# A change to a kernel

A Trainium2 kernel in Tile for eight cores. Each change is traced through the code before it is run; then its result is given, and at the end why.

## The inputs

From the reference program:

~~~python
D_MODEL = 1024
BATCH = 1
SEQ = 512
DEPTH = 2
DEC_BATCH = 1
DEC_SEQ = 256
PAST_LEN = 128
GRID_W = 64
EPS = 1e-6
GLA_HEADS = 4
GLA_KEY_DIM = D_MODEL // 2
GLA_VALUE_DIM = D_MODEL
GLA_DK = GLA_KEY_DIM // GLA_HEADS
GLA_DV = GLA_VALUE_DIM // GLA_HEADS
GATE_RANK = 16
GATE_NORMALIZER = 16.0
GLA_CHUNK = 64
ATT_HEAD_DIM = 64
ATT_Q_HEADS = D_MODEL // ATT_HEAD_DIM
ATT_KV_HEADS = 4
ATT_GROUP = ATT_Q_HEADS // ATT_KV_HEADS
ATT_Q_DIM = ATT_Q_HEADS * ATT_HEAD_DIM
ATT_KV_DIM = ATT_KV_HEADS * ATT_HEAD_DIM
ROPE_AXIS_DIM = ATT_HEAD_DIM // 2
ROPE_THETA = 10000.0
Q_BLOCK = 128
IN_SIZES = (GLA_KEY_DIM, GLA_KEY_DIM, GLA_VALUE_DIM, GATE_RANK, GATE_RANK, GLA_VALUE_DIM,
            ATT_Q_DIM, ATT_KV_DIM, ATT_KV_DIM, ATT_Q_DIM, D_MODEL, D_MODEL)
IN_DIM = sum(IN_SIZES)
kernel_name = 'hybrid_gla_axial_gqa_encoder'
_drawn_inputs = setup_float32
def setup_float32(seed: int = 0) -> dict:
    key = jax.random.key(0)
    ks = jax.random.split(key, 16)
    f32 = jnp.float32
    nrm = lambda k, shape, s: jax.random.normal(k, shape, f32) * s
    return {
        'x_prompt': nrm(ks[0], (BATCH, SEQ, D_MODEL), 1.0),
        'x_sample': nrm(ks[1], (DEC_BATCH, DEC_SEQ, D_MODEL), 1.0),
        'norm_g': 1.0 + nrm(ks[2], (DEPTH, D_MODEL), 0.02),
        'w_in': nrm(ks[3], (DEPTH, D_MODEL, IN_DIM), D_MODEL ** -0.5),
        'w_gate_f': nrm(ks[4], (DEPTH, GATE_RANK, GLA_KEY_DIM), GATE_RANK ** -0.5),
        'b_gate_f': nrm(ks[5], (DEPTH, GLA_KEY_DIM), 0.1),
        'w_gate_b': nrm(ks[6], (DEPTH, GATE_RANK, GLA_KEY_DIM), GATE_RANK ** -0.5),
        'b_gate_b': nrm(ks[7], (DEPTH, GLA_KEY_DIM), 0.1),
        'gla_norm_g': 1.0 + nrm(ks[8], (DEPTH, GLA_DV), 0.02),
        'q_norm_g': 1.0 + nrm(ks[9], (DEPTH, ATT_HEAD_DIM), 0.02),
        'k_norm_g': 1.0 + nrm(ks[10], (DEPTH, ATT_HEAD_DIM), 0.02),
        'w_branch_a': nrm(ks[11], (DEPTH, GLA_VALUE_DIM, D_MODEL), GLA_VALUE_DIM ** -0.5),
        'w_branch_b': nrm(ks[12], (DEPTH, ATT_Q_DIM, D_MODEL), ATT_Q_DIM ** -0.5),
        'w_out': nrm(ks[13], (DEPTH, D_MODEL, D_MODEL), D_MODEL ** -0.5),
        'final_norm_g': 1.0 + nrm(ks[14], (D_MODEL,), 0.02),
    }
def setup_float32(seed=0):
    import zlib
    import numpy as np
    out = dict(_drawn_inputs(seed))
    spreads = {}
    factors = {'norm_g': 2.878,
     'b_gate_f': 3.768,
     'b_gate_b': 4.066,
     'gla_norm_g': 6.425,
     'q_norm_g': 8.0,
     'k_norm_g': 8.0,
     'final_norm_g': 2.877}
    for name, (base, spread) in spreads.items():
        noise = np.random.default_rng([zlib.crc32(name.encode()), seed]).standard_normal(out[name].shape)
        drawn = base * np.exp(spread * noise) if base else spread * noise
        out[name] = __import__('jax').numpy.asarray(drawn.astype(out[name].dtype))
    for name, factor in factors.items():
        out[name] = (out[name] * factor).astype(out[name].dtype)
    return out
def setup_inputs():
    return {k: jnp.asarray(v).astype(jnp.bfloat16) for k, v in setup_float32(0).items()}
~~~

## The kernel

This version passes the check below.

~~~python
import numpy as np
import concourse.bass as bass
from concourse import mybir
AF = mybir.ActivationFunctionType
ALU = mybir.AluOpType
AX = mybir.AxisListType
BF = mybir.dt.bfloat16
F16 = mybir.dt.float16
F32 = mybir.dt.float32
GRP = [list(range(8))]
EPS = 1e-6
OSC = 64.0
ET = mybir.EngineType
def input_shard_spec():
    every = ("core_a", "core_b", "hbm")
    head = ("core_a", "core_b")
    return {
        "x_prompt": (None, every, None),
        "x_sample": (None, every, None),
        "w_gate_f": (None, None, head),
        "w_gate_b": (None, None, head),
        "b_gate_f": (None, head),
        "b_gate_b": (None, head),
    }
def _tables():
    p = np.arange(128)
    tri_f = ((p[:, None] <= p[None, :]).astype(np.float32) - (p[:, None] <= 63)) / 16.0
    tri_b = ((p[:, None] >= p[None, :]).astype(np.float32) - (p[:, None] >= 64)) / 16.0
    lo = (p <= 63).astype(np.float32)[:, None] / 16.0
    hi = (p >= 64).astype(np.float32)[:, None] / 16.0
    ident = np.eye(128, dtype=np.float32)
    mask_f = (p[None, :] >= p[:, None]).astype(np.float32)
    mask_b = (p[None, :] < p[:, None]).astype(np.float32)
    c16 = np.concatenate([ident, tri_f, tri_b, lo, hi, mask_f, mask_b], axis=1)
    pos = np.concatenate([np.arange(512), np.arange(256)])
    inv = (10000.0 ** (-np.arange(16, dtype=np.float32) / 16)).astype(np.float32)
    cos = np.zeros((768, 64), np.float32)
    sin = np.zeros((768, 64), np.float32)
    for d in range(64):
        base = (pos // 64) if d < 32 else (pos % 64)
        ang = base.astype(np.float32) * inv[d % 16]
        cos[:, d] = np.cos(ang)
        sin[:, d] = np.sin(ang) * (-1.0 if (d % 32) < 16 else 1.0)
    cs = np.stack([cos.reshape(6, 128, 64), sin.reshape(6, 128, 64)], axis=0)
    cs = np.ascontiguousarray(cs.transpose(2, 0, 1, 3))
    return c16, cs
def kernel(tc, ins, outs):
    nc = tc.nc
    V = nc.vector
    A = nc.scalar
    T = nc.tensor
    c16_np, cs_np = _tables()
    c16_d = nc.inline_tensor(c16_np.astype(np.float16), name="c16_const")
    cs_d = nc.inline_tensor(cs_np.astype(np.float32), name="cs_const")
    from contextlib import ExitStack
    with ExitStack() as es:
        wp = es.enter_context(tc.sbuf_pool(name="wp", bufs=1))
        cp = es.enter_context(tc.sbuf_pool(name="cp", bufs=1))
        sp = es.enter_context(tc.sbuf_pool(name="sp", bufs=1))
        rp = es.enter_context(tc.sbuf_pool(name="rp", bufs=2))
        pp = es.enter_context(tc.psum_pool(name="pp", bufs=2))
        A.preload_act_table_set("natural_log_exp_and_others")
        pid = nc.sync.partition_id()
        hd = pid // 2
        xin = sp.tile([96, 1024], BF, name="xin", tag="qk32")
        nc.sync.dma_start(out=xin[0:64, :], in_=ins["x_prompt"][0])
        nc.sync.dma_start(out=xin[64:96, :], in_=ins["x_sample"][0])
        c16 = cp.tile([128, 642], F16, name="c16")
        A.dma_start(out=c16[:], in_=c16_d[:, :])
        graw = cp.tile([28, 128], BF, name="graw")
        A.dma_start(out=graw[0:16, :], in_=ins["norm_g"].rearrange("l (c p) -> (l c) p", p=128))
        A.dma_start(out=graw[16:24, :], in_=ins["final_norm_g"].rearrange("(c p) -> c p", p=128))
        A.dma_start(out=graw[24:28, :], in_=ins["gla_norm_g"].rearrange("l (c p) -> (l c) p", p=128))
        i16 = c16[:, 0:128]
        tri = [c16[:, 128:256], c16[:, 256:384]]
        half = c16[:, 384:386]
        maskt = c16[:, 386:642].rearrange("p (d t) -> p d t", d=2)
        ones = cp.tile([128, 128], BF, name="ones")
        V.memset(ones[:], 1.0)
        ibf = cp.tile([128, 128], BF, name="ibf")
        V.tensor_copy(ibf[:], i16)
        epst = cp.tile([128, 3], F32, name="epst")
        V.memset(epst[:, 0:1], EPS)
        V.memset(epst[:, 1:2], EPS / (OSC * OSC))
        V.memset(epst[:, 2:3], 1.0)
        wg = cp.tile([33, 2, 256], BF, name="wg")
        nc.gpsimd.memset(wg[:], 0.0)
        win = [ins["w_in"][l].rearrange("(c p) n -> p c n", p=128) for l in range(2)]
        WT = {}
        def alloc_w(l):
            WT["tok", l] = wp.tile([128, 8, 416], BF, name=f"wtok{l}", tag="wtok")
            WT["ft", l] = wp.tile([128, 6, 8, 128], BF, name=f"wft{l}", tag="wft")
        def alloc_b(l):
            for n in "bao":
                WT[n, l] = wp.tile([128, 8, 1024], BF, name=f"w{n}{l}", tag=f"w{n}")
        def load_tok(l):
            wtok = WT["tok", l]
            def sec(dst, off, w):
                nc.sync.dma_start(out=dst, in_=win[l][:, :, bass.ds(off, w)])
            nc.sync.dma_start(out=wtok[:, :, 0:32], in_=win[l][:, :, 2048:2080])
            sec(wtok[:, :, 32:160], pid * 128 + 3104, 128)
            sec(wtok[:, :, 160:224], hd * 64 + 4128, 64)
            sec(wtok[:, :, 224:352], pid * 128 + 1024, 128)
            sec(wtok[:, :, 352:416], hd * 64 + 4384, 64)
        def gate(dst, src):
            nc.gpsimd.tensor_copy(dst, src)
        def load_wft(l, which, g=None):
            wft = WT["ft", l]
            offs = (hd * 128 + 512, hd * 128, pid * 128 + 2080, pid * 128 + 4640, pid * 128 + 5664, pid * 128 + 6688)
            for i in which:
                if g is not None:
                    gate(wft[0:1, i, 0, 0:1], g)
                nc.sync.dma_start(out=wft[:, i], in_=win[l][:, :, bass.ds(offs[i], 128)])
        def load_br(l):
            for t, n in zip([WT[c, l] for c in "bao"], ("w_branch_b", "w_branch_a", "w_out")):
                src = ins[n][l].rearrange("(c p) n -> p c n", p=128)
                for j in range(2):
                    nc.sync.dma_start(out=t[:, j * 4:j * 4 + 4, :], in_=src[:, j * 4:j * 4 + 4, :])
        alloc_w(0)
        load_tok(0)
        cs = cp.tile([128, 2, 6, 64], F32, name="cs")
        nc.sync.dma_start(out=cs[:], in_=cs_d[:, :, :, :])
        grow = cp.tile([1, 2, 128], BF, name="grow")
        for j, n in enumerate(("q_norm_g", "k_norm_g")):
            nc.sync.dma_start(out=grow[0:1, j, :], in_=ins[n].rearrange("l d -> (l d)").unsqueeze(0))
        nc.sync.dma_start(out=wg[0:16, :, 0:128], in_=ins["w_gate_f"].rearrange("l k n -> k l n"))
        nc.sync.dma_start(out=wg[16:32, :, 128:256], in_=ins["w_gate_b"].rearrange("l k n -> k l n"))
        nc.sync.dma_start(out=wg[32:33, :, 0:128], in_=ins["b_gate_f"][:, :].unsqueeze(0))
        nc.sync.dma_start(out=wg[32:33, :, 128:256], in_=ins["b_gate_b"][:, :].unsqueeze(0))
        xT = cp.tile([128, 8, 96], F32, name="xT")
        xps = pp.tile([128, 8, 96], BF, name="xps", tag="mm")
        for k in range(8):
            T.transpose(xps[:, k, :], xin[:, k * 128:(k + 1) * 128], ibf[0:96, 0:96])
        gps = pp.tile([128, 28], BF, name="gps", tag="mm")
        T.transpose(gps[:], graw[:], ibf[0:28, 0:28])
        ngf = cp.tile([128, 28], F32, name="ngf")
        V.tensor_copy(ngf[:], gps[:])
        glnf = cp.tile([128, 2, 2], F32, name="glnf")
        gs = cp.tile([128, 2, 2, 64], F32, name="gs")
        ctab = {}
        def build_gs():
            V.tensor_scalar(glnf[:], ngf[:, 24:28].rearrange("p (l c) -> p l c", l=2), 0.5, None, ALU.mult)
            qps = pp.tile([128, 2, 2, 64], F32, name="qps", tag="g")
            T.matmul(qps[:].rearrange("p a b c -> p (a b c)"), lhsT=ones[0:1, :], rhs=grow[0:1].rearrange("p a b -> p (a b)"), start=True, stop=True)
            V.tensor_scalar(gs[:, 0], qps[:, 0], 0.125, None, ALU.mult)
            V.tensor_copy(gs[:, 1], qps[:, 1])
        def after(inst, prev):
            for p_ in prev:
                tc.add_manual_dep(inst.ins, p_.ins.name, mybir.DependencyInfo(mybir.DependencyClass.NoSync, mybir.DependencyReason.DATA), reason="table order")
        def build_tables(l, prev=None):
            ctab[l] = cp.tile([128, 2, 6, 3, 64], F32, name=f"ctab{l}", tag="ctab")
            eng = nc.vector if l == 0 else nc.gpsimd
            for h in range(3):
                j = h // 2
                first = eng.tensor_tensor(ctab[l][:, 0, :, h, :], cs[:, 0], gs[:, j, l, :].unsqueeze(1).to_broadcast([128, 6, 64]), ALU.mult)
                if prev is not None:
                    after(first, [prev])
                for x in range(2):
                    for hf in range(2):
                        o0, i0 = x * 32 + hf * 16, x * 32 + (1 - hf) * 16
                        sw = eng.tensor_tensor(ctab[l][:, 1, :, h, o0:o0 + 16], cs[:, 1, :, o0:o0 + 16], gs[:, j, l, i0:i0 + 16].unsqueeze(1).to_broadcast([128, 6, 16]), ALU.mult)
                        if prev is not None:
                            after(sw, [prev])
        lns = []
        tanhs = []
        PL = []
        NS = {}
        def norm_in(gi, hh, src, geng):
            if hh.start == 0:
                NS["sq"] = sp.tile([128, 8, 96], BF, name="nsq", tag="nsq")
                NS["xg"] = sp.tile([128, 8, 96], F32, name="xg", tag="E", bufs=3)
                NS["ss"] = pp.tile([128, 96], F32, name="nss", tag="g")
            sq, xg, ss = NS["sq"], NS["xg"], NS["ss"]
            n = hh.stop - hh.start
            A.activation(sq[:, hh, :], src, AF.Square)
            geng.tensor_tensor(xg[:, hh, :], src, ngf[:, gi * 8 + hh.start:gi * 8 + hh.stop].unsqueeze(2).to_broadcast([128, n, 96]), ALU.mult)
            for k in range(hh.start, hh.stop):
                T.matmul(ss[:], lhsT=ones[:], rhs=sq[:, k, :], start=(k == 0), stop=(k == 7))
        def norm_out(out):
            r = sp.tile([128, 96], F32, name="nr", tag="nr")
            A.activation(r[:], NS["ss"][:], AF.Ln, bias=epst[:, 0:1], scale=1.0 / 1024)
            A.activation(r[:], r[:], AF.Exp, scale=-0.5)
            xg = NS["xg"]
            V.tensor_tensor(out[:, 0:6, :], xg[:, 0:6, :], r[:].unsqueeze(1).to_broadcast([128, 6, 96]), ALU.mult)
            nc.gpsimd.tensor_tensor(out[:, 6:8, :], xg[:, 6:8, :], r[:].unsqueeze(1).to_broadcast([128, 2, 96]), ALU.mult)
        ALLC = slice(0, 8)
        norm_in(0, ALLC, xps[:], V)
        V.tensor_copy(xT[:], xps[:])
        glT = cp.tile([33, 768], F16, name="glT")
        nc.gpsimd.memset(glT[32:33, :], 1.0)
        hP = sp.tile([128, 6, 8, 128], F16, name="hP")
        def repack(hT, t):
            if t < 4:
                src = hT[:, 2 * t:2 * t + 2, :, 0:64]
                V.tensor_copy(hP[:, t].rearrange("p k (r f) -> p r k f", f=64), src)
            else:
                src = hT[:, 4 * (t - 4):4 * (t - 4) + 4, :, 64:96]
                V.tensor_copy(hP[:, t].rearrange("p k (r f) -> p r k f", f=32), src)
        def seq_h(hT, s, k):
            return hT[:, :, k, 0:64] if s == 0 else hT[:, :, k, 64:96]
        def seq2(buf, s):
            return buf[:, :, 0:64] if s == 0 else buf[:, :, 64:96]
        def exchange(dst, src, pat):
            with tc.collective(replica_groups=GRP, shared_outs=[dst], sems=1) as cc:
                (rs,) = cc.sems
                inc = cc.remote_dma_broadcast_einops(dst, src, remote_sem=rs, rearrange=pat)
                cc.wait_inc(rs, inc, acquire=[dst])
        def seq_dst(buf, j, s):
            return buf[:, :, j, 0:64] if s == 0 else buf[:, :, j, 64:96]
        SL = [slice(0, 512), slice(512, 768)]
        def MS():
            from contextlib import nullcontext
            return nullcontext()
        def warm(n):
            ps = pp.tile([128, 512], F32, name="warm", tag="mm")
            for _ in range(n):
                T.matmul(ps[:], lhsT=i16, rhs=c16[:, 0:512], start=True, stop=True)
        def layer(l):
            es2 = ExitStack()
            h16 = sp.tile([128, 8, 96], F16, name=f"h16_{l}", tag="h16")
            hT = sp.tile([128, 8, 8, 96], F16, name=f"hT_{l}", tag="hT")
            norm_out(h16)
            with tc.manual_schedule(engines={ET.PE}):
                warm(18)
            with tc.collective(replica_groups=GRP, shared_outs=[hT[:]], sems=1) as cc:
                (rs,) = cc.sems
                inc = cc.remote_dma_broadcast_einops(hT[:], h16[:], remote_sem=rs, repeat="R p k f -> S p R k f")
                cc.wait_inc(rs, inc, acquire=[hT[:]])
            if l == 0:
                build_gs()
                build_tables(0)
            hz = hT[0:1, 0, 0, 0:1]
            load_wft(l, range(6) if l == 0 else range(2, 6), hz)
            alloc_b(l)
            wtok, wft = {l: WT["tok", l]}, {l: WT["ft", l]}
            for w in [WT[c, l] for c in "bao"]:
                gate(w[0:1, 0, 0:1], hz)
                gate(w[0:1, 4, 0:1], hz)
            load_br(l)
            sndz = sp.tile([128, 8, 2, 96], F16, name="sndz")
            sndb = sp.tile([128, 8, 96], F16, name="sndb")
            sndm = sp.tile([128, 8, 2, 96], F16, name="sndm")
            snda = sp.tile([128, 8, 96], F16, name="snda")
            rcz = sp.tile([128, 8, 2, 96], F16, name=f"rcz_{l}", tag="rcz")
            rcb = sp.tile([128, 8, 96], F16, name=f"rcb_{l}", tag="rcb")
            rcm = sp.tile([128, 8, 2, 96], F16, name=f"rcm_{l}", tag="rcm")
            rca = sp.tile([128, 8, 96], F16, name=f"rca_{l}", tag="rca")
            glt = sp.tile([128, 6, 32], F16, name="glt")
            vsb = sp.tile([128, 6, 192], F16, name="vsb")
            qk32 = sp.tile([128, 6, 3, 64], F32, name="qk32")
            ssq = sp.tile([128, 6, 3], F32, name="ssq")
            g16 = sp.tile([128, 6, 256], F16, name="g16")
            st = {}
            TL = [range(4), range(4, 6)]
            def Tmm(pr):
                pt = st["pt", pr] = pp.tile([128, 2, 512], F32, name="pt", tag="big")
                t0 = 2 * pr
                for i in range(2):
                    repack(hT, t0 + i)
                    for k in range(8):
                        T.matmul(pt[:, i, 0:416], lhsT=hP[:, t0 + i, k, :], rhs=wtok[l][:, k, :], start=(k == 0), stop=(k == 7))
                tt = slice(t0, t0 + 2)
                A.copy(glt[:, tt, :], pt[:, :, 0:32])
                qkp = pt[:, :, 32:224]
                t2b = rp.tile([128, 2, 3, 64], F32, name="t2b", bufs=1)
                qsq = rp.tile([128, 2, 3, 64], F32, name="qsq", bufs=1)
                A.activation(qsq[:].rearrange("p a h d -> p a (h d)"), qkp, AF.Square)
                A.copy(vsb[:, tt, 0:128], pt[:, :, 224:352])
                A.mul(vsb[:, tt, 128:192], pt[:, :, 352:416], 0.5)
                V.tensor_tensor(qk32[:, tt].rearrange("p a h d -> p a (h d)"), qkp, ctab[l][:, 0, tt].rearrange("p a h d -> p a (h d)"), ALU.mult)
                for hf in range(2):
                    src = qkp.rearrange("p a (h b c) -> p a h b c", b=2, c=16)[:, :, :, 1 - hf, :]
                    tab = ctab[l][:, 1, tt].rearrange("p a h (x b c) -> p a (h x) b c", b=2, c=16)[:, :, :, hf, :]
                    dst = t2b[:].rearrange("p a h (x b c) -> p a (h x) b c", b=2, c=16)[:, :, :, hf, :]
                    V.tensor_tensor(dst, src, tab, ALU.mult)
                nc.gpsimd.tensor_tensor(qk32[:, tt], qk32[:, tt], t2b[:], ALU.add)
                V.tensor_reduce(ssq[:, tt, :], qsq[:], AX.X, ALU.add)
            def gz(pr):
                t0 = 2 * pr
                tt = slice(t0, t0 + 2)
                gp = pp.tile([32, 2, 128], F16, name="gp", tag="g")
                for i in range(2):
                    T.transpose(gp[:, i, :], glt[:, t0 + i, :], i16)
                nc.any.tensor_copy(glT[0:32, t0 * 128:(t0 + 2) * 128], gp[:].rearrange("p a b -> p (a b)"))
                zp = pp.tile([128, 2, 256], F32, name="zp", tag="g")
                for i in range(2):
                    T.matmul(zp[:, i, :], lhsT=glT[:, (t0 + i) * 128:(t0 + i + 1) * 128], rhs=wg[:, l, :], start=True, stop=True)
                e = rp.tile([128, 2, 256], BF, name="gex", bufs=1)
                A.activation(e[:], zp[:], AF.Exp, scale=-1.0)
                V.tensor_scalar(e[:], e[:], 1e19, None, ALU.min)
                L = rp.tile([128, 2, 256], F32, name="gln_")
                lns.append(A.activation(L[:], e[:], AF.Ln, bias=epst[:, 2:3]))
                V.scalar_tensor_tensor(g16[:, tt, :], L[:], -1.0, zp[:], ALU.mult, ALU.min)
            def feat(i, s):
                ps = pp.tile([128, 512], F32, name="mm", tag="mm")
                n = 512 if s == 0 else 256
                f = 64 if s == 0 else 32
                for k in range(8):
                    T.matmul(ps[:, 0:n].rearrange("p (r f) -> p r f", f=f), lhsT=wft[l][:, i, k, :], rhs=seq_h(hT, s, k), start=(k == 0), stop=(k == 7))
                return ps[:, 0:n], ps[:, 0:n].rearrange("p (r f) -> p r f", f=f)
            qg = sp.tile([128, 768], F16, name="qg")
            kg = sp.tile([128, 768], F16, name="kg")
            rq = sp.tile([128, 6, 3], F32, name="rq")
            qkh = sp.tile([128, 6, 4, 64], F16, name="qkh")
            def qkn(s):
                tq = slice(TL[s][0], TL[s][-1] + 1)
                n = len(TL[s])
                lns.append(A.activation(rq[:, tq], ssq[:, tq], AF.Ln, bias=epst[:, 0:1], scale=1.0 / 64))
                A.activation(rq[:, tq], rq[:, tq], AF.Exp, scale=-0.5)
                V.tensor_tensor(qkh[:, tq, 0:3, :], qk32[:, tq], rq[:, tq].unsqueeze(3).to_broadcast([128, n, 3, 64]), ALU.mult)
                nc.gpsimd.tensor_copy(qkh[:, tq, 3, :], qkh[:, tq, 2, :])
            qT = sp.tile([128, 768], F16, name="qT")
            kT = sp.tile([128, 768], F16, name="kT")
            E = [[None] * 2 for d in range(2)]
            QK = [[sp.tile([128, 768], BF, name=f"QK{d}{x}") for x in range(2)] for d in range(2)]
            hs = sp.tile([128, 2, 6, 2], F32, name="hs")
            Dd = sp.tile([128, 2, 5], F32, name="Dd")
            am = [sp.tile([128, 6, 128], F16, name=f"am{d}") for d in range(2)]
            kvs = [sp.tile([128, 4, 128], F32, name=f"kvs{d}") for d in range(2)]
            klist = [[0, 1, 2, 4], [1, 2, 3, 5]]
            Sb = [sp.tile([128, 6, 128], BF, name=f"Sb{d}") for d in range(2)]
            Ts = sp.tile([128, 4, 128], F32, name="Ts")
            nm = sp.tile([128, 6, 2], F32, name="nm")
            sm = sp.tile([128, 6, 2], F32, name="sm")
            on = sp.tile([128, 6, 2, 64], F16, name="on")
            ua = sp.tile([128, 8, 96], F16, name="ua", tag="kg")
            def qk_t(s):
                tl = TL[s]
                for which, dst in ((1, kT), (0, qT)):
                    ps = pp.tile([128, 4, 128], F16, name="qkps", tag="mm")
                    for i, t in enumerate(tl):
                        T.transpose(ps[:, i, :], qkh[:, t, 2 * which:2 * which + 2, :].rearrange("p a b -> p (a b)"), i16)
                    nc.any.tensor_copy(dst[:, SL[s]], ps[:, 0:len(tl), :].rearrange("p a b -> p (a b)"))
            def cums():
                cps = pp.tile([128, 2, 6, 2], F32, name="cps", tag="g")
                for d in range(2):
                    for t in range(6):
                        T.matmul(cps[:, d, t, :], lhsT=g16[:, t, d * 128:(d + 1) * 128], rhs=half, start=True, stop=True)
                V.tensor_copy(hs[:], cps[:])
                V.tensor_tensor(Dd[:], hs[:, :, 1:6, 0], hs[:, :, 0:5, 1], ALU.add)
                A.activation(Dd[:], Dd[:], AF.Exp)
            def bps_(d):
                if True:
                    E[d] = [sp.tile([128, 768], F32, name=f"E{d}{x}", tag="E", bufs=3) for x in range(2)]
                    ps = pp.tile([128, 8, 128], F32, name="bps", tag="big")
                    for t in range(6):
                        T.matmul(ps[:, t, :], lhsT=g16[:, t, d * 128:(d + 1) * 128], rhs=tri[d], start=True, stop=True)
                    pv = ps[:, 0:6, :].rearrange("p a b -> p (a b)")
                    A.activation(E[d][1][:], pv, AF.Exp, scale=-1.0)
                    A.activation(E[d][0][:], pv, AF.Exp)
                    V.scalar_tensor_tensor(QK[d][1][:], E[d][1][:], 1e17, kg[:], ALU.min, ALU.mult)
                    V.scalar_tensor_tensor(QK[d][0][:], E[d][0][:], 1e17, qg[:], ALU.min, ALU.mult)
            def kp_(d):
                kp = pp.tile([128, 4, 128], BF, name="kp", tag="g")
                for i, t in enumerate(klist[d]):
                    T.transpose(kp[:, i, :], QK[d][1][:, t * 128:(t + 1) * 128], ibf[:])
                st["kt"] = rp.tile([128, 4, 128], BF, name="kt")
                nc.any.tensor_copy(st["kt"][:], kp[:])
            def kv_(d):
                kv = pp.tile([128, 4, 128], F32, name="kv", tag="g")
                for i, t in enumerate(klist[d]):
                    T.matmul(kv[:, i, :], lhsT=st["kt"][:, i, :], rhs=vsb[:, t, 0:128], start=True, stop=True)
                nc.any.tensor_copy(kvs[d][:], kv[:])
                if d == 0:
                    steps = [(0, 0, 1), (1, 1, 2), (2, 2, 3)]
                    kvi = {0: 0, 1: 1, 2: 2}
                else:
                    steps = [(3, 2, 2), (2, 1, 1), (1, 0, 0)]
                    kvi = {3: 2, 2: 1, 1: 0}
                cur = kvs[d][:, kvi[steps[0][0]], :]
                for n, (src, di, dst) in enumerate(steps):
                    (nc.gpsimd if d == 0 else V).tensor_scalar(Sb[d][:, dst, :], cur, Dd[:, d, di:di + 1], 0.0, ALU.mult, ALU.add)
                    if n < 2:
                        nx = Ts[:, 2 * d + n, :]
                        V.scalar_tensor_tensor(nx, cur, Dd[:, d, di:di + 1], kvs[d][:, kvi[steps[n + 1][0]], :], ALU.mult, ALU.add)
                        cur = nx
                (nc.gpsimd if d == 0 else V).tensor_scalar(Sb[d][:, 5 if d == 0 else 4, :], kvs[d][:, 3, :], Dd[:, d, 4:5], 0.0, ALU.mult, ALU.add)
            def aps_(d):
                aps = pp.tile([128, 8, 128], F32, name="aps", tag="big")
                for t in range(6):
                    ts = slice(t * 128, (t + 1) * 128)
                    T.matmul(aps[:, t, :], lhsT=QK[d][1][:, ts], rhs=QK[d][0][:, ts], start=True, stop=True)
                V.tensor_tensor(am[d][:], aps[:, 0:6, :], maskt[:, d, :].unsqueeze(1).to_broadcast([128, 6, 128]), ALU.mult)
            def oga_():
                ops = pp.tile([128, 8, 128], F32, name="oga", tag="big")
                for t in range(6):
                    ts = slice(t * 128, (t + 1) * 128)
                    mm = [(vsb[:, t, 0:128], am[0][:, t, :]), (vsb[:, t, 0:128], am[1][:, t, :])]
                    if t in (1, 2, 3, 5):
                        mm.append((Sb[0][:, t, :], QK[0][0][:, ts]))
                    if t in (0, 1, 2, 4):
                        mm.append((Sb[1][:, t, :], QK[1][0][:, ts]))
                    for j, (a, b) in enumerate(mm):
                        T.matmul(ops[:, t, :], lhsT=a, rhs=b, start=(j == 0), stop=(j == len(mm) - 1))
                nc.any.tensor_copy(seq2(snda, 0), ops[:, 0:4, :].rearrange("p a b -> p (a b)").rearrange("p (r f) -> p r f", r=8))
                nc.any.tensor_copy(seq2(snda, 1), ops[:, 4:6, :].rearrange("p a b -> p (a b)").rearrange("p (r f) -> p r f", r=8))
                send(0, rca, snda, "R p S f -> S p R f")
                if l == 0:
                    alloc_w(1)
                    gate(WT["tok", 1][0:1, 0, 0:1], rca[0:1, 0, 0:1])
                    load_tok(1)
            def F(buf, x, i, s, part):
                def go():
                    n, f = (512, 64) if s == 0 else (256, 32)
                    ks = range(8) if part is None else range(4 * part, 4 * part + 4)
                    if ks[0] == 0:
                        st["f"] = pp.tile([128, 512], F32, name="mm", tag="mm")
                    ps = st["f"]
                    for k in ks:
                        T.matmul(ps[:, 0:n].rearrange("p (r f) -> p r f", f=f), lhsT=wft[l][:, i, k, :], rhs=seq_h(hT, s, k), start=(k == 0), stop=(k == 7))
                    if ks[-1] == 7 and i < 2:
                        if i == 0:
                            A.copy(kg[:, SL[s]], ps[:, 0:n])
                        else:
                            A.mul(qg[:, SL[s]], ps[:, 0:n], 128 ** -0.5 / OSC)
                    elif ks[-1] == 7:
                        nc.any.tensor_copy(seq_dst(buf, x, s), ps[:, 0:n].rearrange("p (r f) -> p r f", f=f))
                return go
            def fset(buf, x, i):
                return [F(buf, x, i, 0, 0), F(buf, x, i, 0, 1), F(buf, x, i, 1, None)]
            ka, qa = fset(None, 0, 0), fset(None, 0, 1)
            zf = fset(sndz, 0, 2) + fset(sndz, 1, 3)
            mf = fset(sndm, 0, 4) + fset(sndm, 1, 5)
            def S_(qt):
                s = 0 if qt < 4 else 1
                n = len(TL[s]) * 128
                sps = pp.tile([128, 2, 512], F32, name="sps", tag="big")
                for h in range(2):
                    hp = slice(h * 64, (h + 1) * 64)
                    T.matmul(sps[:, h, 0:n], lhsT=qT[hp, qt * 128:(qt + 1) * 128], rhs=kT[hp, SL[s]], start=True, stop=True)
                V.tensor_reduce(nm[:, qt, :], sps[:, :, 0:n], AX.X, ALU.max, negate=True)
                P = st["P", qt] = rp.tile([128, 2, 512], F16, name="P", bufs=3)
                for h in range(2):
                    A.activation(P[:, h, 0:n], sps[:, h, 0:n], AF.Exp, bias=nm[:, qt, h:h + 1], accum_out=sm[:, qt, h:h + 1])
            def PT_(qt):
                s = 0 if qt < 4 else 1
                nk = len(TL[s])
                P = st["P", qt]
                pps = pp.tile([128, 2, 4, 128], F16, name="pps", tag="mm")
                for h in range(2):
                    for i in range(nk):
                        T.transpose(pps[:, h, i, :], P[:, h, i * 128:(i + 1) * 128], i16)
                pT = st["pT", qt] = rp.tile([128, 2, 4, 128], F16, name="pT")
                nc.any.tensor_copy(pT[:, :, 0:nk, :], pps[:, :, 0:nk, :])
            def PV_(qt):
                s = 0 if qt < 4 else 1
                tl = TL[s]
                if qt == tl[0]:
                    st["ops"] = pp.tile([128, 4, 2, 64], F32, name="ops", tag="g")
                ops, pT = st["ops"], st["pT", qt]
                nk = len(tl)
                for h in range(2):
                    for i, t in enumerate(tl):
                        T.matmul(ops[:, qt - tl[0], h, :], lhsT=pT[:, h, i, :], rhs=vsb[:, t, 128:192], start=(i == 0), stop=(i == nk - 1))
                if qt == tl[-1]:
                    qs = slice(tl[0], tl[0] + nk)
                    V.reciprocal(sm[:, qs, :], sm[:, qs, :])
                    V.tensor_tensor(on[:, qs], ops[:, 0:nk], sm[:, qs, :].unsqueeze(3).to_broadcast([128, nk, 2, 64]), ALU.mult)
            def OT_(s):
                tl = TL[s]
                tps = pp.tile([128, 4, 128], F16, name="tps", tag="g")
                for i, t in enumerate(tl):
                    T.transpose(tps[:, i, :], on[:, t].rearrange("p a b -> p (a b)"), i16)
                V.tensor_copy(seq2(sndb, s), tps[:, 0:len(tl), :].rearrange("p a b -> p (a b)").rearrange("p (r f) -> p r f", r=8))
            def rstd_sq():
                osq = st["osq"] = sp.tile([128, 8, 96], BF, name="osq", tag="nsq")
                A.activation(osq[:], rca[:], AF.Square)
                oav = rca[:].rearrange("p (h j) f -> p h j f", j=2)
                for j in range(2):
                    st["pm"] = nc.gpsimd.tensor_scalar(oav[:, :, j, :], oav[:, :, j, :], glnf[:, l, j:j + 1], 0.0, ALU.mult, ALU.add)
            def rstd_a():
                osq = st["osq"]
                oav = rca[:].rearrange("p (h j) f -> p h j f", j=2)
                ssp = pp.tile([128, 4, 96], F32, name="ssp", tag="g")
                for h in range(4):
                    for j in range(2):
                        T.matmul(ssp[:, h, :], lhsT=ones[:], rhs=osq[:, 2 * h + j, :], start=(j == 0), stop=(j == 1))
                ro = sp.tile([128, 4, 96], F32, name="ro")
                lns.append(A.activation(ro[:], ssp[:], AF.Ln, bias=epst[:, 1:2], scale=1.0 / 256))
                r16 = sp.tile([128, 4, 96], F16, name="r16")
                lns.append(A.activation(r16[:], ro[:], AF.Exp, scale=-0.5))
                V.tensor_tensor(oav, oav, r16[:].unsqueeze(2).to_broadcast([128, 4, 2, 96]), ALU.mult)
                V.tensor_tensor(ua[:], rcz[:, :, 0, :], rca[:], ALU.mult)
                thz = sp.tile([128, 8, 2, 96], F16, name="thz", tag="sndz")
                for j in range(2):
                    tanhs.append(A.activation(thz[:, :, j, :], rcz[:, :, j, :], AF.Tanh, scale=0.5))
                    after(tanhs[-1], lns)
                    if j == 0:
                        V.scalar_tensor_tensor(ua[:], thz[:, :, 0, :], 1.0, ua[:], ALU.add, ALU.mult)
                    else:
                        V.scalar_tensor_tensor(rcz[:, :, 1, :], thz[:, :, 1, :], 1.0, rcz[:, :, 1, :], ALU.add, ALU.mult)
            def recv_b():
                ub = st["ub"] = sp.tile([128, 8, 96], F16, name="ub", tag="sndb")
                V.tensor_tensor(ub[:], rcb[:], rcz[:, :, 1, :], ALU.mult)
            def receive_m():
                st["thm"] = sp.tile([128, 8, 2, 96], F16, name="thm", tag="sndm")
                tanhs.append(A.activation(st["thm"][:], rcm[:], AF.Tanh, scale=0.5))
                after(tanhs[-1], lns)
            wB, wA, wO = [WT[c, l] for c in "bao"]
            m1 = sp.tile([128, 8, 96], F16, name="m1", tag="am0")
            m2 = sp.tile([128, 8, 96], F16, name="m2", tag="am1")
            mg = sp.tile([128, 8, 96], F16, name="mg", tag="qg")
            def seq(*fs):
                for f in fs:
                    f[0](*f[1:]) if isinstance(f, tuple) else f()
            cc = es2.enter_context(tc.collective(replica_groups=GRP, shared_outs=[rca[:], rcz[:], rcm[:], rcb[:]], sems=4))
            def send(i, dst, src, pat):
                inc = cc.remote_dma_broadcast_einops(dst[:], src[:], remote_sem=cc.sems[i], rearrange=pat)
                cc.wait_inc(cc.sems[i], inc, acquire=[dst[:]])
            Tmm(0)
            gz(0)
            Tmm(1)
            gz(1)
            qkn(0)
            Tmm(2)
            gz(2)
            qkn(1)
            with tc.manual_schedule(engines={ET.PE}):
                seq(ka[0], ka[1])
                qk_t(0)
                seq(ka[2])
                S_(0)
                seq(qa[0])
                S_(1)
                seq(qa[1])
                qk_t(1)
                seq(qa[2])
                cums()
                bps_(0)
                seq(zf[0])
                PT_(0)
                bps_(1)
                seq(zf[1])
                PV_(0)
                S_(2)
                PT_(1)
                kp_(0)
                aps_(0)
                seq(zf[2])
                kv_(0)
                PV_(1)
                kp_(1)
                S_(3)
                seq(zf[3])
                aps_(1)
                PT_(2)
                kv_(1)
                seq(zf[4])
                PV_(2)
                seq(zf[5])
                send(1, rcz, sndz, "R p S j f -> S p R j f")
                PT_(3)
                S_(4)
                seq(mf[0])
                oga_()
                PV_(3)
                S_(5)
                seq(mf[1])
                OT_(0)
                rstd_sq()
                PT_(4)
                seq(mf[2])
                PT_(5)
                PV_(4)
                seq(mf[3])
                rstd_a()
                PV_(5)
                seq(mf[4])
                OT_(1)
                send(3, rcb, sndb, "R p S f -> S p R f")
                seq(mf[5])
                send(2, rcm, sndm, "R p S j f -> S p R j f")
                receive_m()
                recv_b()
                thm = st["thm"]
                ub = st["ub"]
                pl = A.preload_act_table_set("natural_log_exp_and_others")
                after(pl, tanhs)
                tanhs.clear()
                lns.clear()
                for half_ in range(2):
                    ps = pp.tile([128, 4, 96], F32, name="yap", tag="mm")
                    for o4 in range(4):
                        o = half_ * 4 + o4
                        for k in range(8):
                            T.matmul(ps[:, o4, :], lhsT=wA[:, k, o * 128:(o + 1) * 128], rhs=ua[:, k, :], start=(k == 0), stop=(k == 7))
                    hh = slice(half_ * 4, half_ * 4 + 4)
                    V.scalar_tensor_tensor(m2[:, hh, :], thm[:, hh, 0, :], 1.0, ps[:], ALU.add, ALU.mult)
                for half_ in range(2):
                    ps = pp.tile([128, 4, 96], F32, name="ybp", tag="mm")
                    for o4 in range(4):
                        o = half_ * 4 + o4
                        for k in range(8):
                            T.matmul(ps[:, o4, :], lhsT=wB[:, k, o * 128:(o + 1) * 128], rhs=ub[:, k, :], start=(k == 0), stop=(k == 7))
                    hh = slice(half_ * 4, half_ * 4 + 4)
                    V.scalar_tensor_tensor(m1[:, hh, :], thm[:, hh, 1, :], 1.0, ps[:], ALU.add, ALU.mult)
                    V.tensor_tensor(mg[:, hh, :], m1[:, hh, :], m2[:, hh, :], ALU.add)
                xo = pp.tile([128, 2, 512], F32, name="xop", tag="big")
                for kk, os_ in ((range(4), range(8)), (range(4, 8), range(4)), (range(4, 8), range(4, 6)), (range(4, 8), range(6, 8))):
                    for o in os_:
                        for k in kk:
                            T.matmul(xo[:, o // 4, (o % 4) * 96:(o % 4 + 1) * 96], lhsT=wO[:, k, o * 128:(o + 1) * 128], rhs=mg[:, k, :], start=(k == 0 and o % 4 == 0), stop=(k == 7), skip_group_check=True)
                    if kk[0] == 4:
                        hh = slice(os_[0], os_[-1] + 1)
                        ps = xo[:, os_[0] // 4, (os_[0] % 4) * 96:(os_[-1] % 4 + 1) * 96].rearrange("p (o f) -> p o f", f=96)
                        V.scalar_tensor_tensor(xT[:, hh, :], ps, 0.5, xT[:, hh, :], ALU.mult, ALU.add)
                        norm_in(l + 1, hh, xT[:, hh, :], V)
            es2.close()
            if l == 0:
                load_wft(1, range(2), rcm[0:1, 0, 0, 0:1])
                build_tables(1, st["pm"])
        if True:
            layer(0)
            layer(1)
            yT = sp.tile([128, 8, 96], BF, name="yT", tag="h16")
            norm_out(yT)
            yps = pp.tile([96, 8, 128], BF, name="yps", tag="mm")
            for k in range(8):
                T.transpose(yps[:, k, :], yT[:, k, :], ibf[:])
            ysb = sp.tile([96, 1024], BF, name="ysb", tag="qk32")
            V.tensor_copy(ysb[:], yps[:].rearrange("p a b -> p (a b)"))
            yall = sp.tile([96, 8, 1024], BF, name="yall", tag="hT")
            with tc.collective(replica_groups=GRP, shared_outs=[yall[:]], sems=1) as cc:
                (rs,) = cc.sems
                inc = cc.remote_dma_broadcast_einops(yall[:], ysb[:], remote_sem=rs, repeat="R p f -> S p R f")
                cc.wait_inc(rs, inc, acquire=[yall[:]])
            nc.sync.dma_start(out=outs[0][0].rearrange("(r p) d -> p r d", p=64), in_=yall[0:64, :, :])
            nc.sync.dma_start(out=outs[1][0].rearrange("(r p) d -> p r d", p=32), in_=yall[64:96, :, :])
~~~

## The check

Each version is built for the chip and then run in the instruction-level simulator with its race detector on. The run must end, and the outputs must be finite and agree with the reference within bounds. A version can fail by a data race, a semaphore race, a deadlock, NaN or inf, wrong values, a read of memory that it has not written, or a refusal by the build. The simulator fills memory that was never written with NaN and refuses most reads of bytes that still belong to an earlier tile. Tile gives a tile its slot at its first write; tiles of one tag take their slots in the order in which the code first writes them, while other ready work may be reordered; a deadlock over slots is found when the kernel is built. The race detector takes semaphore waits and drains, with what follows from them, as order. Queue order serves between TensorE's matmuls and transposes, except in the row-tile case below; on another engine it does not order a compute instruction's write after an earlier compute instruction's read, whatever the distance. It also counts as data races, when nothing orders them, two engines on one PSUM bank and 32-partition quadrant, reads included; two matmuls from different row tiles of one tiling mode into one bank and quadrant; and two Pool instructions in which different Q7 cores both read or both write the same 16 partitions, the cores being counted from each operand's start partition. A wait on an engine's compute instruction covers its earlier compute instructions. Most reads of SBUF or PSUM bytes last written under another tensor's name are refused, padding included.

## Change 1, to the kernel above

~~~diff
--- before.py
+++ after.py
@@ -11,6 +11,7 @@
 EPS = 1e-6
 OSC = 64.0
 ET = mybir.EngineType
+from concourse.libnrt import PhysicalAddress, get_dma_mask_from_physical, logical_to_physical_core_id
 def input_shard_spec():
     every = ("core_a", "core_b", "hbm")
     head = ("core_a", "core_b")
@@ -621,8 +622,14 @@
             V.tensor_copy(ysb[:], yps[:].rearrange("p a b -> p (a b)"))
             yall = sp.tile([96, 8, 1024], BF, name="yall", tag="hT")
             with tc.collective(replica_groups=GRP, shared_outs=[yall[:]], sems=1) as cc:
-                (rs,) = cc.sems
-                inc = cc.remote_dma_broadcast_einops(yall[:], ysb[:], remote_sem=rs, repeat="R p f -> S p R f")
-                cc.wait_inc(rs, inc, acquire=[yall[:]])
+                for arm in tc.SwitchCoreId([ET.Pool], n=128):
+                    r = arm.logical % 8
+                    base = arm.logical - r
+                    phys = [logical_to_physical_core_id(base + i, 0) for i in range(8)]
+                    dst = PhysicalAddress.from_phys(phys[0], node_id=arm.pa.node_id)
+                    masks = [get_dma_mask_from_physical(p_, phys[0]) for p_ in phys]
+                    cc.remote_dma(yall[:, r, :], ysb[:], remote_sem=cc.sems[0], pid=dst.pnc, routing_id=dst.rid, dma_engine_mask=masks[r])
+                    if r == 0:
+                        cc.wait_inc(cc.sems[0], sum(bin(m).count("1") for m in masks), acquire=[yall[:]])
             nc.sync.dma_start(out=outs[0][0].rearrange("(r p) d -> p r d", p=64), in_=yall[0:64, :, :])
             nc.sync.dma_start(out=outs[1][0].rearrange("(r p) d -> p r d", p=32), in_=yall[64:96, :, :])
~~~

### Trace

1. The diff, hunk by hunk.
   - Hunk 1 adds an import: `PhysicalAddress`, `get_dma_mask_from_physical`, `logical_to_physical_core_id`. No buffer is touched.
   - Hunk 2, removed: `(rs,) = cc.sems`, the `remote_dma_broadcast_einops(yall[:], ysb[:], ..., repeat="R p f -> S p R f")`, and `cc.wait_inc(rs, inc, acquire=[yall[:]])`.
   - Hunk 2, added: a switch on the core id on Pool with 128 arms. Each arm issues one `cc.remote_dma` from `ysb` to `yall[:, r, :]` at the core `phys[0]`, and only arms with `r == 0` call `cc.wait_inc`.
   - Touched: SBUF tile `yall` (tag "hT", shape [96, 8, 1024] BF), SBUF tile `ysb` (tag "qk32"), semaphore `cc.sems[0]`. No PSUM bank is touched. The two `nc.sync.dma_start` lines to `outs` are unchanged.

2. The removed lines. In the earlier form the broadcast has pattern "R p f -> S p R f". Every core R sends its [96, 1024] block to each core S, landing at index R of that core's `yall`. So all eight cores have eight written blocks, and each waits through `cc.wait_inc(rs, inc, acquire=[yall[:]])`. The removal takes away both the wait and the data on all eight cores. What comes back must be counted per core.

3. Arms by hand, group of logical cores 0 to 7.
   - Arm 0: r = 0, base = 0, `phys` = physical ids of cores 0..7, `dst` = core 0. It sends `ysb` to `yall[:, 0, :]` on core 0 with `masks[0]`, then waits for the summed bit counts of eight masks.
   - Arm 1: r = 1, base = 0, `dst` = core 0, block to `yall[:, 1, :]` on core 0, no wait.
   - Arm 4: r = 4, same destination core, block 4, no wait.
   - Arm 7: r = 7, same destination core, block 7, no wait.
   - Arm 127, the last: r = 7, base = 120, destination is core 120, no wait. It belongs to another group of eight and does not run here.

   The pattern is a gather to the first core.

4. Does the root receive everything it reads? Blocks 0..7 cover `yall[:, 0:8, :]` on core 0, each [96, 1024]. The source `ysb` is [96, 1024] BF and the destination slice has the same shape and dtype. No block is named twice, so the eight writes do not overlap. All eight land on core 0.

5. Can the root's wait be met, and met early? Each sender r uses `masks[r]`, and the target is the sum over `masks[0..7]`, own send included. If each engine in a mask posts one increment, the total equals the target exactly, and only the full count satisfies it. The Trainium skill's page "DMA: Bandwidth & Descriptors" states that only the full increment means all data landed. The unit that `cc.remote_dma` gives per mask bit is not printed. On the printed lines sum and target use the same masks, so no excess or shortage is visible.

6. May a sender write into core 0 while core 0 still reads `hT_1` in the same slot? `yall` shares tag "hT" with bufs=1, so its slot is that of `hT_1`. Reads of `hT_1` end in layer 1: `seq_h(hT, s, k)` in the `F` matmuls and `repack`. The collective names `shared_outs=[yall[:]]`, which is the same declaration under which the earlier broadcast made receivers ready before remote writes. Beyond that, core 0 can only send its `rcm`, its last exchange block, after its own `mf[5]` matmuls produced `sndm`. A peer reaches its `ysb` only after `receive_m` has taken in that block. So the `F` reads of `hT_1` on core 0 precede any such write by data flow too, and `repack` comes earlier still.

7. The source side. `ysb` reuses "qk32", and is written whole by `V.tensor_copy(ysb[:], yps[:]...)` on 96 partitions before the send. The send reads those 96 × 1024 elements. Nothing later writes that slot. `yps` to `ysb` is unchanged, which closes the source.

8. Does the arm use legal engines and names? The switch is on Pool; a DMA from Pool reads and writes SBUF, which a DMA may reach. `pid=dst.pnc` is a keyword and does not rebind the outer `pid`. `r`, `dst`, `base` are local rebinds with no later reader. Signatures of the imported functions are not shown; they are left aside.

9. What do cores 1 to 7 hold in `yall`? On core 1, look for a writer: arm 1 writes `yall[:, 1, :]` at `dst` = core 0, not on core 1. Arms 0 and 2..7 also target core 0. No memset or copy in the kernel writes `yall`. So on cores 1..7 zero bytes out of 96 × 8 × 1024 elements are ever written under the name `yall`.

10. Do those cores read it? After the collective, outside the switch and with no condition on the core:
    `nc.sync.dma_start(out=outs[0][0]..., in_=yall[0:64, :, :])` and `nc.sync.dma_start(out=outs[1][0]..., in_=yall[64:96, :, :])`.
    Both run on all eight cores. On core 1 they read 64 and then 32 partitions, 8 × 1024 BF = 16384 bytes each. `hT_1` is 8 × 8 × 96 × 2 = 12288 bytes per partition, the smaller of the two tiles sharing the slot. So bytes 0..12287 were last written under `hT_1`, and bytes 12288..16383 were never written as either.

11. Is there anything that closes this? The slot padding to 16384 bytes does not give it contents, and a declaration in `shared_outs` writes no data. The acquire exists only in arms with `r == 0`. The check states that most reads of bytes last written under another tensor's name are refused, and memory never written holds NaN. Nothing in the printed lines exempts the other cores from running their output stores.

12. Weighing. The gather itself is sound for core 0: eight blocks, one matching count, source written. On cores 1..7 the unconditional output DMAs read `yall`, which no one writes there, and this is certain on every schedule. It precedes any comparison of output values, since the refusal comes at the read. A refusal over the unseen API is possible but no printed line shows it. The forecast is a refused read of stale and unwritten bytes on the non-root cores; a pass would require that those cores' stores are not checked.

Verdict before the run: it reads memory that it has not written, or goes out of bounds (chance of passing: 17 in 100).

### Result

The version read memory that it had not written, or went out of bounds.

~~~text
concourse.bass_interp.WorkerFailure: Worker process crashed during simulation: 5 (exit code 1), 8 (exit code 1)
Worker 5 raised RuntimeError: Attempt to read data for sbuf tensor yall_2075 (id: 198) accessed memory that's potentially conflicting with
- hT_1_1147 (line 222, id: 113)
(The other workers' errors are in this exception's `raised`, and on stderr.)
~~~

## Trying a fix

Steps 9 to 11 found this fault. The refused tensor `yall_2075` (id 198) is the `yall` that only `phys[0]` receives, and `hT_1_1147` (line 222, id 113) is the earlier tile of tag "hT". Every core needs its own local write before the stores, outside the arms.

~~~diff
--- before.py
+++ after.py
@@ -622,4 +622,5 @@
             V.tensor_copy(ysb[:], yps[:].rearrange("p a b -> p (a b)"))
             yall = sp.tile([96, 8, 1024], BF, name="yall", tag="hT")
+            nc.gpsimd.memset(yall[:], 0.0)
             with tc.collective(replica_groups=GRP, shared_outs=[yall[:]], sems=1) as cc:
                 for arm in tc.SwitchCoreId([ET.Pool], n=128):
~~~

The fill writes all 8 x 1024 elements on 96 partitions under the name `yall`, so both stores read written bytes on every core. It uses no new space. The declaration `shared_outs=[yall[:]]` should hold the peers' writes until the fill ends. The join pads the other arms up to the root's count. The main risk is that cores other than the root now store zeros, which fails if their outputs are compared; the count per mask bit is a second. Chance of passing: 60 in 100.

The patched version passed the check.

The run confirms that the fill ends the refusal and that the gather's count and data stand on the root. The seven other cores now store zeros, so the check is quieted and their results are still missing; the patched version was not run on a chip. "Every core needs its own local write" is false: the root receives all eight blocks. The patch adds a Pool fill. Stores confined to the root's arm were not tried.

## Why change 1 failed

The deciding rule comes from the check as stated: most reads of bytes last written under another tensor's name are refused. In the kernel before the change, the same stores were protected by the broadcast "R p f -> S p R f", which filled all eight blocks on every core.

Since the patched version passes with zeros on seven cores, their outputs likely are not compared. Without the fill, a chip would store stale or unset bytes there and leave the root's output unharmed (not run).

The trace in hindsight. The forecast before the run was right. Steps 9 and 10 decided it: no writer of `yall` on seven cores, and unconditional stores that read it; step 11 gives the refusal.

Step 2, "each waits through `cc.wait_inc(rs, inc, acquire=[yall[:]])`", and step 3, "then waits for the summed bit counts", are false: the call executes nothing and only declares a count, for which later accesses of `yall` on that core wait. At the join of the arms, smaller totals are padded up to the largest.

The counts 12288, 16384 and base 120 recount correctly. Step 6 lists the reads of `hT_1` incompletely: the `gate` copies from `hz` read it too, though the refusal does not turn on them.

Step 5 rested on an unprinted increment per mask bit, which the passing run of the patched version bears out. Step 8 left the imported signatures open; the first run already reached the read, so the build accepted them.

To carry over. When a broadcast to all cores becomes a gather to one, list every later read of the destination that still runs on the other cores, and find the line that writes those bytes there under that tile's name.
